# A change to a kernel

A Trainium2 kernel in Tile. Each change is traced through the code before it is run; then its result is given, and at the end why.

## The inputs

From the reference program:

~~~python
D_MODEL = 1024
BATCH = 1
SEQ = 512
DEPTH = 2
GRID_W = 64
CTX_LEN = 256
EPS = 1e-6
F_FLOOR = 1e-20
N_MOD = 6
HG_WIDTH = 512
HG_HEADS = 4
HG_DIM = HG_WIDTH // HG_HEADS
CHUNK = 16
SC_WIDTH = 512
SC_HALF = SC_WIDTH // 2
CONV_W = 3
IN_COLS = 5 * HG_WIDTH + 3 * SC_WIDTH
SPLITS = tuple(HG_WIDTH * i for i in range(1, 6)) + (5 * HG_WIDTH + SC_WIDTH, 5 * HG_WIDTH + 2 * SC_WIDTH)
PEER_HEADS = 8
PEER_QDIM = 256
PEER_HALF = PEER_QDIM // 2
N_KEYS = 128
N_EXPERTS = N_KEYS * N_KEYS
PEER_TOPK = 16
PEER_BLOCK = 128
kernel_name = 'hybrid_hgrn2_shortconv_peer_dit'
_drawn_inputs = setup_inputs
def setup_inputs(seed: int = 0) -> dict:
    key = jax.random.key(seed)
    ks = jax.random.split(key, 17)
    nrm = lambda k, shape, scale: jax.random.normal(k, shape, jnp.float32) * scale
    mix_w = HG_WIDTH + SC_WIDTH
    return {
        'x': nrm(ks[0], (BATCH, SEQ, D_MODEL), 1.0),
        'c': nrm(ks[1], (BATCH, D_MODEL), 1.0),
        'ctx': nrm(ks[2], (BATCH, CTX_LEN, D_MODEL), 1.0),
        'c_ctx': nrm(ks[3], (D_MODEL,), 1.0),
        'w_mod': nrm(ks[4], (DEPTH, D_MODEL, N_MOD * D_MODEL), 0.5 * D_MODEL ** -0.5),
        'b_mod': nrm(ks[5], (DEPTH, N_MOD * D_MODEL), 0.01),
        'norm1_g': 1.0 + nrm(ks[6], (DEPTH, D_MODEL), 0.1),
        'norm2_g': 1.0 + nrm(ks[7], (DEPTH, D_MODEL), 0.1),
        'w_in': nrm(ks[8], (DEPTH, D_MODEL, IN_COLS), D_MODEL ** -0.5),
        'conv_w': nrm(ks[9], (DEPTH, CONV_W, SC_WIDTH), CONV_W ** -0.5),
        'w_out': nrm(ks[10], (DEPTH, mix_w, D_MODEL), mix_w ** -0.5),
        'lb_logits': nrm(ks[11], (DEPTH, 2, HG_WIDTH), 0.5),
        'peer_wq': nrm(ks[12], (DEPTH, D_MODEL, PEER_HEADS * PEER_QDIM), D_MODEL ** -0.5),
        'peer_subkeys': nrm(ks[13], (DEPTH, PEER_HEADS, 2, N_KEYS, PEER_HALF), PEER_HALF ** -0.5),
        'peer_u': nrm(ks[14], (DEPTH, N_EXPERTS, D_MODEL), D_MODEL ** -0.5),
        'peer_v': nrm(ks[15], (DEPTH, N_EXPERTS, D_MODEL), PEER_HEADS ** -0.5),
        'final_g': 1.0 + nrm(ks[16], (D_MODEL,), 0.1),
    }
def setup_inputs(seed=0):
    import zlib
    import numpy as np
    out = dict(_drawn_inputs(seed))
    spreads = {}
    factors = {'ctx': 32.958, 'c_ctx': 21.648}
    for name, (base, spread) in spreads.items():
        noise = np.random.default_rng([zlib.crc32(name.encode()), seed]).standard_normal(out[name].shape)
        drawn = base * np.exp(spread * noise) if base else spread * noise
        out[name] = __import__('jax').numpy.asarray(drawn.astype(out[name].dtype))
    for name, factor in factors.items():
        out[name] = (out[name] * factor).astype(out[name].dtype)
    return out
~~~

## The kernel

This version passes the check below. Parts that the changes do not touch are left out, as marked.

~~~python
from contextlib import ExitStack
import numpy as np
import concourse.bass as bass
import concourse.tile as tile
from concourse import mybir
from concourse._compat import with_exitstack
F = mybir.dt.float32
R = mybir.dt.float32r
U8 = mybir.dt.uint8
U32 = mybir.dt.uint32
I32 = mybir.dt.int32
AF = mybir.ActivationFunctionType
OP = mybir.AluOpType
PSUM = bass.MemoryType.PSUM
DRAM = bass.MemoryType.DRAM
P = 128
KC = 8
TX = 512
TC = 256
T = TX + TC
NB = T // P
NCB = TC // P
HEADS = 4
PH = 8
TOPK = 16
NCAND = TOPK * TOPK // 2 + TOPK // 2
# ... lines 27 to 35 stand in the diff
    def at(self, k, lo, hi):
        return self.c[:, k, lo:hi] if hi <= TC else self.x[:, k, lo - TC:hi - TC]
class Kern:
    def __init__(self, ctx, tc, a):
        self.ctx, self.tc, self.nc, self.a = ctx, tc, tc.nc, a
        self.depth = a["w_in"].shape[0]
    def pool(self, name, bufs=1, space=None, stack=None, side=None):
        kw = {} if space is None else {"space": space}
        if side:
            kw["side"] = side
        if space != DRAM:
            kw["reuse_waits"] = "tile"
# ... lines 48 to 53 stand in the diff
        self.dram = self.pool("dram", space=DRAM)
        self.ident = c.tile([P, P], F, name="ident")
        nc.sync.dma_start(self.ident, a["ident"])
        self.ones = c.tile([P, 1], F, name="ones")
        nc.vector.memset(self.ones, 1.0)
        self.ones32 = c.tile([P, 32], F, name="ones32")
        nc.vector.memset(self.ones32, 1.0)
        self.selm = c.tile([P, P], F, name="selm")
        nc.vector.memset(self.selm, 0.0)
        self.selc = c.tile([P, 1], F, name="selc")
        nc.vector.memset(self.selc, 0.0)
        for q in range(0, P, 32):
            nc.vector.memset(self.selc[q:q + 1], 1.0)
            nc.vector.tensor_copy(self.selm[q:q + 2, 0:2], self.ident[0:2, 0:2])
        self.res = self.streams()
        L = self.depth
        condr = c.tile([P, KC, 2], F, name="condr")
# ... lines 71 to 77 stand in the diff
        self.bmod = c.tile([P, L, 48], F, name="bmod")
        nc.sync.dma_start(self.bmod, a["b_mod"])
        self.ng = c.tile([P, 2 * L + 1, KC], F, name="ng")
        nc.sync.dma_start(self.ng, a["gains"])
        self.cw = c.tile([P, L, 4, 3], F, name="cw")
# ... lines 83 to 94 left out
        for l in range(1, L):
            nc.vector.tensor_tensor(mx, mx, lg[:, l], op=OP.max)
        for l in range(L):
            nc.vector.tensor_tensor(lg[:, l], lg[:, l], mx, op=OP.subtract)
        nc.scalar.activation(lg, lg, AF.Exp)
        sm = c.tile([P, 8], F, name="sm")
        nc.vector.tensor_copy(sm, lg[:, 0])
        for l in range(1, L):
            nc.vector.tensor_tensor(sm, sm, lg[:, l], op=OP.add)
        nc.vector.reciprocal(sm, sm)
# ... lines 105 to 121 stand in the diff
        return Streams(self.cst.tile([P, KC, TC], F, name="resc", tag="resc", bufs=1),
                       self.cst.tile([P, KC, TX], F, name="resx", tag="resx", bufs=1))
    def bank(self, shape, name):
        self.turn += 1
        tag = self.banks[self.turn % len(self.banks)]
        return self.psum(shape, tag, 2 if tag == "ga" else 1, name)
    def mods(self, l, cols, pool, tag, bufs):
        nc = self.nc
        for ct in cols:
# ... lines 131 to 147 left out
            if g in (1, 4):
                n = 0 if g == 1 else 1
                s = self.scl[l][:, n, 2 * h:2 * h + 2]
                gb = self.ng[:, 2 * l + n, 2 * h:2 * h + 2].unsqueeze(2).to_broadcast([P, 2, 2])
# ... lines 152 to 158 left out
        nc.vector.tensor_scalar(v, st, scale, EPS, op0=OP.mult, op1=OP.add)
        nc.scalar.activation(s, v, AF.Ln)
        nc.scalar.activation(r, s, AF.Exp, scale=-0.5)
# ... lines 162 to 170 left out
    def norm_close(self, nm):
        t0, nt, pp = nm
# ... lines 173 to 175 left out
    def norm_add(self, nm, c):
        t0, nt, pp = nm
# ... lines 178 to 181 left out
    def norm_end(self, nm, name):
        nc = self.nc
        t0, nt, part = nm
        nb = nt // P
        st = self.psum([P, nb], self.stat, 1, "nst2")
        for b in range(nb):
            nc.tensor.matmul(st[:, b:b + 1], part[:, b * P:(b + 1) * P], self.selc, start=True, stop=True)
        r = self.rsqrt_rows(st, nb, 1.0 / (KC * P), name)
        rb = self.bank([P, nt], "rb")
        for b in range(nb):
            self.bcast_rows(r, b, rb[:, b * P:(b + 1) * P])
        return rb
    def norm_all(self, t0, nt):
        nm = self.norm_begin(t0, nt)
# ... lines 196 to 202 stand in the diff
        sh = self.mod[l][:, 3 * n * KC:(3 * n + 1) * KC, stream]
        sc = self.scl[l][:, n, :, stream]
        for c in range(KC):
            t = self.wp.tile([P, nt], F, name="nt", tag="sq", bufs=2)
            nc.vector.scalar_tensor_tensor(t, self.res.at(c, t0, t0 + nt), sc[:, c:c + 1], rb,
                                           op0=OP.mult, op1=OP.mult)
# ... lines 209 to 218 stand in the diff
                nc.scalar.activation(hi[:, c], hf, AF.Copy)
                nc.vector.tensor_tensor(lo[:, c], hf, hi[:, c].bitcast(F), op=OP.subtract)
            else:
# ... lines 222 to 228 stand in the diff
            nc.sync.dma_start(raw, src)
# ... lines 230 to 251 stand in the diff
    @staticmethod
    def parts(pt, with_c=True):
        out = [(pt[:, :TX], slice(TC, T))]
        if with_c:
            out.append((pt[:, TX:TX + TC], slice(0, TC)))
        return out
    def mixer(self, l):
        nc, a, tc = self.nc, self.a, self.tc
        last = l == self.depth - 1
        with ExitStack() as es:
            self.sm = self.pool(f"sm{l}", stack=es)
            hp = self.pool(f"h{l}", stack=es)
            self.gp = self.pool(f"gla{l}", stack=es)
            def hbuf(n):
# ... lines 266 to 292 stand in the diff
            self.res = self.streams()
            self.nms = (None if last else self.norm_begin(0, TC)), self.norm_begin(TC, TX)
            for c in range(KC):
                old = self.g("t", 3)
# ... lines 297 to 303 stand in the diff
                                                   op0=OP.mult, op1=OP.add)
                    self.norm_add(self.nms[1 - s], c)
            self.nms = [n and self.norm_close(n) for n in self.nms]
    def g(self, name, bufs=1, shape=None, dt=F):
        return self.gp.tile(shape or [P, T], dt, name=name, tag=name, bufs=bufs)
    def gla_in(self, l, h, wi, hx, hc, hcq):
        nc = self.nc
        pt = self.proj(wi[h], hx, hc)
        iv = self.g("iv")
        for src, sl in self.parts(pt):
            nc.scalar.activation(iv[:, sl], src, AF.Copy)
        v = self.to_rows(iv, "v", 2)
        P_, k_ = [], []
        for d in range(2):
# ... lines 318 to 335 stand in the diff
        q = self.g("q", 2)
        for src, sl in self.parts(pt, hcq is not None):
            nc.scalar.activation(q[:, sl], src, AF.Copy)
        return P_, k_, q, v
    def gla_gate(self, h, wi, hx, hcq):
# ... lines 341 to 349 stand in the diff
        out = self.g(name, bufs, [P, NB, P])
        for c0, n in ((0, NCB), (NCB, NB - NCB)):
            pt = self.bank([P, 512], "tr")
            for i in range(n):
                nc.tensor.transpose(pt[:, i * P:(i + 1) * P], src[:, (c0 + i) * P:(c0 + i + 1) * P], self.ident)
            nc.scalar.activation(out[:, c0:c0 + n].rearrange("p a b -> p (a b)"), pt[:, :n * P], AF.Copy)
        return out
    def gla(self, l, h, st, gate, last):
        nc = self.nc
        (pf, pb), (kf, kb), q, v = st
        q0 = TC if last else 0
        c0 = q0 // P
        groups = [(NCB, NB - NCB)] if last else [(0, NCB), (NCB, NB - NCB)]
        att = self.g("att")
        rf, rb = self.g("rf"), self.g("rb")
        def seg(x, m, lo=0):
            return x[:, lo:].rearrange("p (g two m) -> p g two m", two=2, m=m)
        def scores(qh, kh, lev):
            for ca, n in groups:
# ... lines 369 to 377 stand in the diff
        ks = self.g("kh", 2)
# ... lines 379 to 384 stand in the diff
            qh, kh = self.g("qh", 2), self.g("kh", 2)
            P_f, P_b = seg(pf, m), seg(pb, m)
            R_f, R_b = seg(rf, m), seg(rb, m)
            eq, ek = seg(qh, m, q0), seg(kh, m, q0)
            nc.scalar.activation(eq[:, :, 1], seg(pf, m, q0)[:, :, 1], AF.Exp)
            nc.scalar.activation(eq[:, :, 0], seg(pb, m, q0)[:, :, 0], AF.Exp)
            nc.vector.tensor_tensor(qh[:, q0:], qh[:, q0:], q[:, q0:], op=OP.mult)
            if m > 1:
                nc.scalar.activation(ek[:, :, 0], seg(rf, m, q0)[:, :, 0], AF.Exp)
                nc.scalar.activation(ek[:, :, 1], seg(rb, m, q0)[:, :, 1], AF.Exp)
                nc.vector.tensor_tensor(ek[:, :, 0], ek[:, :, 0], seg(kf, m, q0)[:, :, 0], op=OP.mult)
                nc.vector.tensor_tensor(ek[:, :, 1], ek[:, :, 1], seg(kb, m, q0)[:, :, 1], op=OP.mult)
# ... lines 397 to 399 left out
            scores(qh, kh, lev)
            G = T // (2 * m)
            pfl = P_f[:, :, 0, m - 1:m].to_broadcast([P, G, m])
            pfo = P_f[:, :, 1, m - 1:m].to_broadcast([P, G, m])
            pbe = P_b[:, :, 0, 0:1].to_broadcast([P, G, m])
# ... lines 405 to 416 stand in the diff
            lev += 1
        for P_ in (pf, pb):
            nc.scalar.activation(P_, P_, AF.Exp)
        states = []
        for d, (E, R_, k) in enumerate(((pf, rf, kf), (pb, rb, kb))):
            nc.scalar.activation(R_, R_, AF.Exp)
            nc.vector.tensor_tensor(R_, R_, k, op=OP.mult)
            ko = self.to_rows(R_, "qh", 2)
            S = self.g(f"S{d}", 1, [P, NB, P])
            order = list(range(NB)) if d == 0 else list(range(NCB))[::-1] + list(range(NCB, NB))[::-1]
# ... lines 427 to 439 left out
        gs = gate()
# ... lines 441 to 443 left out
        for gi, (ca, n) in enumerate(groups):
            pt = self.bank([P, 512], "o")
            for i in range(n):
                c = ca + i
                sl = slice(c * P, (c + 1) * P)
# ... lines 449 to 460 left out
        for ca, n in groups:
            pt = self.bank([P, 512], "orb")
            for i in range(n):
                self.bcast_rows(r, ca - c0 + i, pt[:, i * P:(i + 1) * P])
            tsl = slice(ca * P, (ca + n) * P)
            nc.vector.tensor_tensor(self.oc.at(h, tsl.start, tsl.stop), og[:, tsl], pt[:, :n * P], op=OP.mult)
    def conv(self, l, j, wi, hx, hcq, last):
# ... lines 468 to 480 stand in the diff
        def acc(d, s, i):
            nc.vector.scalar_tensor_tensor(d, s, w[i], d, op0=OP.mult, op1=OP.add)
        if wc:
            acc(o[:, 1:TC], u[:, 0:TC - 1], 0)
            acc(o[:, 0:TC - 1], u[:, 1:TC], 2)
        if j < 2:
            og = o[:, TC:].rearrange("p (r w) -> p r w", w=64)
            ug = u[:, TC:].rearrange("p (r w) -> p r w", w=64)
            acc(og[:, :, 1:], ug[:, :, :63], 0)
            acc(og[:, :, :63], ug[:, :, 1:], 2)
        else:
            acc(o[:, TC + 64:], u[:, TC:T - 64], 0)
            acc(o[:, TC:T - 64], u[:, TC + 64:], 2)
        pt = self.proj(wi[24 + j], hx, hcq)
        for src, sl in self.parts(pt, wc):
            nc.vector.tensor_tensor(self.oc.at(4 + j, sl.start, sl.stop), o[:, sl], src, op=OP.mult)
# ... lines 497 to 504 left out
    def top_bufs(self, pool, name):
        return [pool.tile([P, 2 * PH, TOPK], F, name=f"top{name}", tag=f"top{name}", bufs=1),
                pool.tile([P, 2 * PH, TOPK], U32, name=f"tix{name}", tag=f"tix{name}", bufs=1),
                pool.tile([P, PH, TOPK], F, name=f"ctop{name}", tag=f"ctop{name}", bufs=1),
                pool.tile([P, PH, TOPK], U32, name=f"cix{name}", tag=f"cix{name}", bufs=1)]
# ... lines 510 to 520 left out
    def select(self, pool, tb, nh):
        nc = self.nc
        top, tix, ctop, cix = tb
        S = PH * TOPK
# ... lines 525 to 544 left out
        for p in range(2):
            rf = rr[p].rearrange("p (a b) -> p a b", b=TOPK)
            ix = pool.tile([P, PH, TOPK], F, name="ix", tag=f"ix{p}", bufs=1)
            for h in range(0, PH, nh):
                full = [P, nh, TOPK, TOPK]
                oh = pool.tile(full, F, name="oh", tag="oh", bufs=1)
# ... lines 551 to 556 left out
        e = pool.tile([P, PH, TOPK], F, name="gate", tag="gate", bufs=1)
        nc.vector.tensor_tensor(e, ctop, ctop[:, :, 0:1].to_broadcast([P, PH, TOPK]), op=OP.subtract)
        nc.scalar.activation(e, e, AF.Exp)
        s = pool.tile([P, PH], F, name="gsum", tag="gsum", bufs=1)
        nc.vector.tensor_reduce(s, e, op=OP.add, axis=mybir.AxisListType.X)
        nc.vector.reciprocal(s, s)
        nc.vector.tensor_tensor(e, e, s.unsqueeze(2).to_broadcast([P, PH, TOPK]), op=OP.mult)
        return out[0], out[1], e.rearrange("p a b -> p (a b)")
# ... lines 565 to 631 stand in the diff
        for k, src in enumerate((i1, i2, gate)):
            pt = self.bank([P, P], "gtr")
            nc.tensor.transpose(pt, src, self.ident)
            t = kp.tile([P, P], F, name=f"gt{k}", tag=f"gt{k}", bufs=2)
            nc.scalar.activation(t, pt, AF.Copy)
            tr.append(t)
        t1, t2, tg = tr
        tn = kp.tile([P, P], F, name="gtn", tag="gtn", bufs=2)
        nc.scalar.activation(tn, tg, AF.Copy, scale=-1.0)
        for q in range(P // 32):
            stg = kp.tile([P, P, 32], F, name="stg", tag="big", bufs=2)
            for r in range(0, 32, 8):
                t0 = q * 32 + r
                A = kp.tile([P, 8, P], F, name="oA", tag="oA", bufs=2)
                B = kp.tile([P, 8, P], F, name="oB", tag="oB", bufs=2)
                full = [P, ND, P]
                nc.vector.tensor_tensor(B[:, :ND], t2[:, t0:t0 + ND].unsqueeze(2).to_broadcast(full),
                                        self.iota.unsqueeze(1).to_broadcast(full), op=OP.is_equal)
                for s in range(ND, 8):
                    t = t0 + s
                    nc.scalar.activation(B[:, s], self.iota, AF.Abs, scale=-1.0, bias=t2[:, t:t + 1])
                    nc.scalar.activation(B[:, s], B[:, s], AF.Relu, scale=tn[:, t:t + 1], bias=tg[:, t:t + 1])
                for s in range(ND):
                    t = t0 + s
                    nc.vector.tensor_scalar(A[:, s], self.iota, t1[:, t:t + 1], tg[:, t:t + 1],
                                            op0=OP.is_equal, op1=OP.mult)
                full = [P, 8 - ND, P]
                nc.vector.tensor_tensor(A[:, ND:], t1[:, t0 + ND:t0 + 8].unsqueeze(2).to_broadcast(full),
                                        self.iota.unsqueeze(1).to_broadcast(full), op=OP.is_equal)
# ... lines 661 to 681 stand in the diff
        for g in range(P // NG):
            ws = []
# ... lines 684 to 756 stand in the diff
            self.sm = self.pool("fsm", stack=es)
            rb = self.norm_end(self.norm_all(TC, TX), "f")
            for c in range(KC):
                o = self.sm.tile([P, TX], F, name="fo", tag="fo", bufs=3)
                nc.vector.scalar_tensor_tensor(o, self.res.x[:, c], self.ng[:, 2 * self.depth, c:c + 1], rb,
                                               op0=OP.mult, op1=OP.mult)
                nc.sync.dma_start(self.a["out"][:, c], o)
    def later(self, n):
        for l, ct in self.todo[:n]:
            self.mods(l, [ct], self.sm, "wmod", 2)
        del self.todo[:n]
# ... lines 768 to 773 stand in the diff
            self.stat = "mo" if l else "st"
            if l == 0:
                self.mods(l, range(8), self.wp, "wraw", 3)
            self.mixer(l)
            self.tap(f"mix{l}")
            self.banks = ["ga", "ga", "mo"]
            self.stat = "st"
# ... lines 781 to 793 left out
def arrays_of(x, c, ctx, c_ctx, w_mod, b_mod, norm1_g, norm2_g, w_in, conv_w, w_out,
              lb_logits, peer_wq, peer_subkeys, peer_u, peer_v, final_g):
    L = w_in.shape[0]
# ... lines 797 to 799 left out
    d = {
# ... lines 801 to 806 left out
        "w_mod": w_mod.reshape(L, KC, P, 24, 256).transpose(0, 3, 2, 1, 4),
        "b_mod": b_mod.reshape(L, 48, P).transpose(2, 0, 1),
        "gains": gains.reshape(2 * L + 1, KC, P).transpose(2, 0, 1),
        "w_in": _tiles(w_in),
        "conv_w": conv_w.reshape(L, 3, 4, P).transpose(3, 0, 2, 1),
        "w_out": _tiles(w_out),
        "lb_logits": lb_logits.reshape(L, 8, P).transpose(2, 0, 1),
        "wq": _tiles(peer_wq),
        "subkeys": peer_subkeys.reshape(L, 2 * PH, P, P).transpose(0, 3, 1, 2),
# ... lines 816 to 823 stand in the diff
    from concourse.bass_utils import run_bass_kernel_spmd
    arrays = arrays_of(**{k: np.asarray(v) for k, v in inputs.items()})
    nc = bacc.Bacc("TRN2", target_bir_lowering=False, num_devices=1)
    aps = {k: nc.dram_tensor("in_" + k, v.shape, mybir.dt.from_np(v.dtype), kind="ExternalInput").ap()
           for k, v in arrays.items()}
    aps["out"] = nc.dram_tensor("out_0", (P, KC, TX), F, kind="ExternalOutput").ap()
    with tile.TileContext(nc, schedule_with_timeline_sim=True) as tc:
        kernel_body(tc, aps)
    r = run_bass_kernel_spmd(nc, [{"in_" + k: v for k, v in arrays.items()}], core_ids=[0])
    o = r.results[0]["out_0"]
    return np.ascontiguousarray(o.transpose(2, 1, 0).reshape(1, TX, KC * P))
~~~

## The check

Each version is built for the chip and then run in the instruction-level simulator with its race detector on. The run must end, and the outputs must be finite and agree with the reference within bounds. A version can fail by a data race, a semaphore race, a deadlock, NaN or inf, wrong values, a read of memory that it has not written, or a refusal by the build. The simulator fills memory that was never written with NaN and refuses most reads of bytes that still belong to an earlier tile. Tile gives a tile its slot at its first write; tiles of one tag take their slots in the order in which the code first writes them, while other ready work may be reordered; a deadlock over slots is found when the kernel is built. The race detector takes semaphore waits and drains, with what follows from them, as order. Queue order serves between TensorE's matmuls and transposes, except in the row-tile case below; on another engine it does not order a compute instruction's write after an earlier compute instruction's read, whatever the distance. It also counts as data races, when nothing orders them, two engines on one PSUM bank and 32-partition quadrant, reads included; two matmuls from different row tiles of one tiling mode into one bank and quadrant; and two Pool instructions in which different Q7 cores both read or both write the same 16 partitions, the cores being counted from each operand's start partition. A wait on an engine's compute instruction covers its earlier compute instructions. Most reads of SBUF or PSUM bytes last written under another tensor's name are refused, padding included.

## Change 1, to the kernel above

~~~diff
--- before.py
+++ after.py
@@ -27,9 +27,14 @@
 NEG = -3.0e38
 EPS = 1e-6
 TINY = 2.0 ** -60
+HUGE = 1.0e37
 WPRIO = 300
-AHEAD = 20
+AHEAD = 22
 ND = 5
+LATE = 0
+HOLD = 2
+LASTK = [4, 5, 6, 7, 0, 1, 2, 3]
+POOL_LO = True
 class Streams:
     def __init__(self, c, x):
         self.c, self.x = c, x
@@ -48,6 +53,7 @@
         return (stack or self.ctx).enter_context(self.tc.tile_pool(name=name, bufs=bufs, **kw))
     def setup(self):
         nc, a = self.nc, self.a
+        self.tables()
         c = self.cst = self.pool("cst")
         self.ps = self.pool("ps", space=PSUM)
         self.turn = 0
@@ -71,7 +77,10 @@
         nc.sync.dma_start(condr, a["cond"])
         self.cond = c.tile([P, KC, 32], F, name="cond")
         nc.vector.memset(self.cond, 0.0)
-        nc.scalar.activation(self.cond[:, :, 0:2], condr, AF.Silu)
+        e, r = self.cond[:, :, 2:4], self.cond[:, :, 4:6]
+        nc.scalar.activation(e, condr, AF.Exp, scale=-1.0)
+        self.neg_recip1(e, e, r)
+        nc.vector.scalar_tensor_tensor(self.cond[:, :, 0:2], r, -1.0, condr, op0=OP.mult, op1=OP.mult)
         for t0, nt, src in ((0, TC, "ctx"), (TC, TX, "x")):
             for c0 in range(0, KC, 4):
                 nc.sync.dma_start((self.res.x if t0 else self.res.c)[:, c0:c0 + 4], a[src][:, c0:c0 + 4])
@@ -105,17 +114,29 @@
         for l in range(L):
             nc.vector.tensor_tensor(lg[:, l], lg[:, l], sm, op=OP.mult)
         self.lb = c.tile([P, L, 8], F, name="lb")
-        self.oml = c.tile([P, L, 8], F, name="oml")
+        self.noml = c.tile([P, L, 8], F, name="noml")
         cum = c.tile([P, 8], F, name="cum")
         nc.vector.tensor_copy(cum, lg[:, 0])
         for l in range(L):
             if l:
                 nc.vector.tensor_tensor(cum, cum, lg[:, l], op=OP.add)
             nc.vector.tensor_tensor(self.lb[:, l], cum, lg[:, 0], op=OP.subtract)
-        nc.vector.tensor_scalar(self.oml, self.lb, -1.0, 1.0, op0=OP.mult, op1=OP.add)
+        nc.vector.tensor_scalar(self.noml, self.lb, 1.0, None, op0=OP.subtract)
         self.mod = [c.tile([P, 48, 2], F, name=f"mod{l}") for l in range(L)]
         self.scl = [c.tile([P, 2, KC, 2], F, name=f"scl{l}") for l in range(L)]
         self.wp = self.pool("wp")
+    def tables(self, *after):
+        with ExitStack() as es:
+            for ins in after:
+                es.enter_context(self.tc.issue_after(ins))
+            self.nc.scalar.preload_act_table_set("natural_log_exp_and_others")
+    def neg_recip1(self, e, a, r):
+        nc = self.nc
+        nc.vector.tensor_scalar(e, e, HUGE, None, op0=OP.min)
+        nc.scalar.activation(r, e, AF.Ln, bias=1.0)
+        nc.scalar.activation(r, r, AF.Exp, scale=-1.0)
+        nc.vector.scalar_tensor_tensor(a, e, 1.0, r, op0=OP.add, op1=OP.mult)
+        nc.vector.scalar_tensor_tensor(r, a, 2.0, r, op0=OP.subtract, op1=OP.mult)
     def psum(self, shape, tag, bufs, name=None):
         return self.ps.tile(shape, F, name=name or tag, tag=tag, bufs=bufs)
     def streams(self):
@@ -196,7 +217,7 @@
         for c in range(KC):
             self.norm_add(nm, c)
         return self.norm_close(nm)
-    def norm_mod(self, nm, l, n, stream, hi, lo, hd=None):
+    def norm_mod(self, nm, l, n, stream, hi, lo, hd=None, b0=0):
         nc = self.nc
         t0, nt = nm[:2]
         rb = self.norm_end(nm, f"n{n}")
@@ -209,10 +230,11 @@
             if hd is not None:
                 hf = self.sm.tile([P, nt], F, name="hf", tag="hf", bufs=1)
                 nc.scalar.activation(hf, t, AF.Identity, bias=sh[:, c:c + 1])
-                pt = self.bank([P, nt], "htp")
-                for b in range(nt // P):
-                    nc.tensor.transpose(pt[:, b * P:(b + 1) * P], hf[:, b * P:(b + 1) * P], self.ident)
-                ht = self.sm.tile([P, nt], F, name="ht", tag="ht", bufs=1)
+                ng = nt - b0 * P
+                pt = self.psum([P, ng], self.stat, 1, "htp")
+                for b in range(nt // P - b0):
+                    nc.tensor.transpose(pt[:, b * P:(b + 1) * P], hf[:, (b0 + b) * P:(b0 + b + 1) * P], self.ident)
+                ht = self.sm.tile([P, ng], F, name="ht", tag="ht", bufs=1)
                 nc.scalar.activation(ht, pt, AF.Copy)
                 nc.sync.dma_start(hd[:, :, c * P:(c + 1) * P].rearrange("b p d -> p b d"),
                                   ht.rearrange("p (b d) -> p b d", d=P))
@@ -222,7 +244,7 @@
                 nc.scalar.activation(hi[:, c], t, AF.Identity, bias=sh[:, c:c + 1])
                 nc.vector.scalar_tensor_tensor(lo[:, c], t, sh[:, c:c + 1], hi[:, c].bitcast(F),
                                                op0=OP.add, op1=OP.subtract)
-    def weights(self, src):
+    def weights(self, src, eng=None):
         nc = self.nc
         with self.tc.high_priority(offset=WPRIO):
             raw = self.wp.tile([P, KC, P], F, name="wraw", tag="wraw", bufs=3)
@@ -230,22 +252,22 @@
             hi = self.wp.tile([P, KC, P], R, name="whi", tag="whi", bufs=3)
             nc.scalar.activation(hi, raw, AF.Copy)
             lo = self.wp.tile([P, KC, P], R, name="wlo", tag="wlo", bufs=3)
-            nc.vector.tensor_tensor(lo, raw, hi.bitcast(F), op=OP.subtract)
+            (eng or nc.vector).tensor_tensor(lo, raw, hi.bitcast(F), op=OP.subtract)
         return hi, lo
-    def mm3(self, out, w, a, n_out=None):
+    def mm3(self, out, w, a, n=None, order=range(KC)):
         nc = self.nc
         (wh, wl), (ah, al) = w, a
-        for k in range(KC):
-            nc.tensor.matmul(out, wh[:, k], ah[:, k], start=k == 0, stop=False)
-            nc.tensor.matmul(out, wh[:, k], al[:, k], start=False, stop=False)
-            nc.tensor.matmul(out, wl[:, k], ah[:, k], start=False, stop=k == KC - 1)
-    def proj(self, src, hx, hc):
+        for i, k in enumerate(order):
+            nc.tensor.matmul(out, wh[:, k], ah[:, k, :n], start=i == 0, stop=False)
+            nc.tensor.matmul(out, wh[:, k], al[:, k, :n], start=False, stop=False)
+            self.mm = nc.tensor.matmul(out, wl[:, k], ah[:, k, :n], start=False, stop=i == KC - 1)
+    def proj(self, src, hx, hc, order=range(KC)):
         w = self.weights(src)
         pt = self.psum([P, 1024], "pj", 2)
         if hx is not None:
-            self.mm3(pt[:, :TX], w, hx)
+            self.mm3(pt[:, :TX], w, hx, order=order)
         if hc is not None:
-            self.mm3(pt[:, TX:TX + TC], w, hc)
+            self.mm3(pt[:, TX:TX + TC], w, hc, order=order)
         if self.todo:
             self.later(2)
         return pt
@@ -266,27 +288,33 @@
                 return [hp.tile([P, KC, n], R, name=f"h{n}{i}", tag=f"h{n}{i}", bufs=1) for i in "hl"]
             hc, hx = hbuf(TC), hbuf(TX)
             nmc, nmx = self.nms
+            if l:
+                self.tables(*self.gelus)
             self.norm_mod(nmx or self.norm_all(TC, TX), l, 0, 0, *hx)
-            self.norm_mod(nmc or self.norm_all(0, TC), l, 0, 1, *hc)
+            if not last:
+                self.norm_mod(nmc or self.norm_all(0, TC), l, 0, 1, *hc)
             oc = self.oc = self.streams()
             hcq = None if last else hc
             wi = a["w_in"][l]
             if last:
-                for h in range(HEADS):
-                    self.conv(l, h, wi, hx, hcq, last)
+                self.norm_mod(self.norm_all(0, TC), l, 0, 1, *hc)
             st = self.gla_in(l, 0, wi, hx, hc, hcq)
             for h in range(HEADS):
                 self.gla(l, h, st, lambda: self.gla_gate(h, wi, hx, hcq), last)
                 if h + 1 < HEADS:
                     st = self.gla_in(l, h + 1, wi, hx, hc, hcq)
-                if not last:
+                if not last or h < HEADS - HOLD:
                     self.conv(l, h, wi, hx, hcq, last)
+            if last:
+                with tc.issue_after(self.first):
+                    for h in range(HEADS - HOLD, HEADS):
+                        self.conv(l, h, wi, hx, hcq, last)
             oh = [None, None]
             for s, (n, t0) in enumerate(((TX, TC), (TC, 0))):
                 if s == 1 and last:
                     break
                 oh[s] = hbuf(n)
-                for c in [4, 5, 6, 7, 0, 1, 2, 3]:
+                for c in LASTK:
                     nc.scalar.activation(oh[s][0][:, c], oc.at(c, t0, t0 + n), AF.Copy)
                     nc.vector.tensor_tensor(oh[s][1][:, c], oc.at(c, t0, t0 + n),
                                             oh[s][0][:, c].bitcast(F), op=OP.subtract)
@@ -297,7 +325,7 @@
                 nc.sync.dma_start(old[:, TC:], a["x"][:, c] if l == 0 else self.xd[:, c])
                 if not last:
                     nc.sync.dma_start(old[:, :TC], a["ctx"][:, c])
-                pt = self.proj(a["w_out"][l, c], oh[0], oh[1])
+                pt = self.proj(a["w_out"][l, c], oh[0], oh[1], LASTK)
                 for s, (src, sl) in enumerate(self.parts(pt, not last)):
                     g1 = self.mod[l][:, 2 * KC + c, s:s + 1]
                     nc.vector.scalar_tensor_tensor(self.res.at(c, sl.start, sl.stop), src, g1, old[:, sl],
@@ -318,18 +346,18 @@
             pt = self.proj(wi[4 + 4 * d + h], hx, hc)
             f, k = self.g(f"P{d}", 2), self.g(f"k{d}", 2)
             for src, sl in self.parts(pt):
-                nc.scalar.activation(f[:, sl], src, AF.Sigmoid)
-                nc.scalar.activation(k[:, sl], src, AF.Sigmoid, scale=-1.0)
+                nc.scalar.activation(k[:, sl], src, AF.Exp, scale=-1.0)
             lb = self.lb[:, l, 4 * d + h:4 * d + h + 1]
-            om = self.oml[:, l, 4 * d + h:4 * d + h + 1]
-            nc.vector.tensor_scalar(k, k, om, None, op0=OP.mult)
-            nc.vector.tensor_scalar(f, f, om, lb, op0=OP.mult, op1=OP.add)
+            nom = self.noml[:, l, 4 * d + h:4 * d + h + 1]
             lo = self.g("t", 3)
+            self.neg_recip1(k, lo, f)
+            nc.vector.scalar_tensor_tensor(k, k, nom, f, op0=OP.mult, op1=OP.mult)
+            nc.scalar.activation(f, f, AF.Identity, scale=nom, bias=lb)
             nc.vector.tensor_scalar(lo, f, 1e-20, TINY, op0=OP.max, op1=OP.min)
             nc.vector.tensor_scalar(f, f, TINY, None, op0=OP.max)
             nc.scalar.activation(f, f, AF.Ln)
             nc.scalar.activation(lo, lo, AF.Ln, scale=1.0 / TINY)
-            nc.vector.tensor_tensor(f, f, lo, op=OP.add)
+            nc.gpsimd.tensor_tensor(f, f, lo, op=OP.add)
             P_.append(f)
             k_.append(k)
         pt = self.proj(wi[12 + h], hx, hcq)
@@ -341,9 +369,11 @@
         nc = self.nc
         pt = self.proj(wi[16 + h], hx, hcq)
         gs = self.g("gs")
+        r = self.g("t", 3)
         for src, sl in self.parts(pt, hcq is not None):
-            nc.scalar.activation(gs[:, sl], src, AF.Sigmoid)
-            nc.vector.tensor_tensor(gs[:, sl], gs[:, sl], src, op=OP.mult)
+            nc.scalar.activation(gs[:, sl], src, AF.Exp, scale=-1.0)
+            self.neg_recip1(gs[:, sl], gs[:, sl], r[:, sl])
+            nc.vector.scalar_tensor_tensor(gs[:, sl], r[:, sl], -1.0, src, op0=OP.mult, op1=OP.mult)
         return gs
     def to_rows(self, src, name, bufs):
         nc = self.nc
@@ -369,9 +399,7 @@
                 pt = self.bank([P, 512], "sc")
                 for i in range(n):
                     sl = slice((ca + i) * P, (ca + i + 1) * P)
-                    nc.tensor.matmul(pt[:, i * P:(i + 1) * P], kh[:, sl], qh[:, sl], start=True, stop=True)
-                for i in range(n):
-                    pass
+                    self.mm = nc.tensor.matmul(pt[:, i * P:(i + 1) * P], kh[:, sl], qh[:, sl], start=True, stop=True)
                 mk = self.mask[:, lev].unsqueeze(1).to_broadcast([P, n, P])
                 dst = att[:, ca * P:(ca + n) * P].rearrange("p (a b) -> p a b", b=P)
                 nc.vector.copy_predicated(dst, mk, pt[:, :n * P].rearrange("p (a b) -> p a b", b=P))
@@ -379,6 +407,7 @@
         nc.vector.tensor_tensor(ks[:, q0:], kf[:, q0:], kb[:, q0:], op=OP.add)
         nc.gpsimd.memset(att, 0.0)
         scores(q, ks, 0)
+        self.first = self.mm.ins
         m = 1
         lev = 1
         while m < P:
@@ -405,12 +434,12 @@
             pbo = P_b[:, :, 1, 0:1].to_broadcast([P, G, m])
             if m == 1:
                 nc.vector.tensor_copy(R_f[:, :, 0], pfo)
-                nc.vector.memset(R_f[:, :, 1], 0.0)
+                nc.gpsimd.memset(R_f[:, :, 1], 0.0)
                 nc.vector.tensor_copy(R_b[:, :, 1], pbe)
-                nc.vector.memset(R_b[:, :, 0], 0.0)
+                nc.gpsimd.memset(R_b[:, :, 0], 0.0)
             else:
-                nc.vector.tensor_tensor(R_f[:, :, 0], R_f[:, :, 0], pfo, op=OP.add)
-                nc.vector.tensor_tensor(R_b[:, :, 1], R_b[:, :, 1], pbe, op=OP.add)
+                nc.gpsimd.tensor_tensor(R_f[:, :, 0], R_f[:, :, 0], pfo, op=OP.add)
+                nc.gpsimd.tensor_tensor(R_b[:, :, 1], R_b[:, :, 1], pbe, op=OP.add)
             nc.vector.tensor_tensor(P_f[:, :, 1], P_f[:, :, 1], pfl, op=OP.add)
             nc.vector.tensor_tensor(P_b[:, :, 0], P_b[:, :, 0], pbo, op=OP.add)
             m *= 2
@@ -468,13 +497,14 @@
         nc = self.nc
         wc = not last
         pt = self.proj(wi[20 + j], hx, hcq)
-        u = self.g("t", 3)
+        tmp = ("cv", 2) if last else ("t", 3)
+        u = self.g(*tmp)
         for src, sl in self.parts(pt, wc):
             nc.scalar.activation(u[:, sl], src, AF.Copy)
         pt = self.proj(wi[28 + j], hx, hcq)
         for src, sl in self.parts(pt, wc):
             nc.vector.tensor_tensor(u[:, sl], u[:, sl], src, op=OP.mult)
-        o = self.g("t", 3)
+        o = self.g(*tmp)
         w = [self.cw[:, l, j, i:i + 1] for i in range(3)]
         q0 = TC if last else 0
         nc.vector.tensor_scalar(o[:, q0:], u[:, q0:], w[1], None, op0=OP.mult)
@@ -565,67 +595,80 @@
     def peer(self, l):
         nc, a, tc = self.nc, self.a, self.tc
         last = l == self.depth - 1
+        gb = [NB - 1] if last else list(range(NCB))
+        db = [b for b in range(NCB, NB) if b not in gb]
+        nt = len(db) * P
         with ExitStack() as es:
             dr = self.pool(f"dr{l}", stack=es, space=DRAM)
-            gd = dr.tile([P // 4, P, TX // 32, 4, 32], F, name="gd")
+            gd = dr.tile([P // 4, P, nt // 32, 4, 32], F, name="gd")
+            ad = dr.tile([AHEAD, P, 2, nt], F, name="ad")
+            hd = dr.tile([len(gb), P, KC * P], F, name="hd")
+            sd = dr.tile([len(gb), PH, P, 2, P], F, name="sd")
             hp = self.pool(f"ph{l}", stack=es)
             ap = self.pool(f"pa{l}", stack=es)
-            if not last:
-                hd = dr.tile([NCB, P, KC * P], F, name="hd")
-                sd = dr.tile([NCB, PH, P, 2, P], F, name="sd")
             hx = [hp.tile([P, KC, TX], R, name=f"hx{i}") for i in "hl"]
+            early = 0 if last else 1
+            picks = [[hp.tile([P, PH * TOPK], dt, name=f"pick{n}{b}") for n, dt in (("i", I32), ("g", F))] for b in gb]
             with ExitStack() as es2:
                 kp = self.pool(f"pk{l}", stack=es2)
                 self.sm = kp
                 hc = None
-                if not last:
+                nmc, nmx = self.nms
+                self.nms = None, None
+                if last:
+                    self.norm_mod(nmx, l, 1, 0, *hx, hd=hd, b0=NB - NCB - 1)
+                else:
                     hcb = kp.tile([P, 2, KC, TC], R, name="hcb", tag="big", bufs=2)
                     hc = [hcb[:, 0], hcb[:, 1]]
-                nmc, nmx = self.nms
-                self.nms = None, None
-                self.norm_mod(nmx, l, 1, 0, *hx)
-                if not last:
+                    self.norm_mod(nmx, l, 1, 0, *hx)
                     self.norm_mod(nmc, l, 1, 1, *hc, hd=hd)
-                tbs = [self.top_bufs(kp, b) for b in range(NCB, NB)]
+                tbs = {b: self.top_bufs(kp, b) for b in gb[:early] + db}
                 for i in range(2 * PH):
                     sk = kp.tile([P, P], F, name="sk", tag="sk", bufs=3)
                     nc.sync.dma_start(sk, a["subkeys"][l, :, i])
                     pt = self.proj(a["wq"][l, i], hx, hc)
-                    qr = kp.tile([P, T], F, name="qr", tag="qr", bufs=2)
+                    qr = kp.tile([P, T], F, name="qr", tag="oA", bufs=2)
                     for src, sl in self.parts(pt, not last):
                         nc.scalar.activation(qr[:, sl], src, AF.Copy)
-                    sc = kp.tile([P, NB, P], F, name="sc", tag="sc", bufs=2)
+                    sc = kp.tile([P, NB, P], F, name="sc", tag="oB", bufs=2)
                     for ca, n in ([] if last else [(0, NCB)]) + [(NCB, NB - NCB)]:
                         pt = self.bank([P, 512], "scp")
                         for j in range(n):
                             nc.tensor.matmul(pt[:, j * P:(j + 1) * P], qr[:, (ca + j) * P:(ca + j + 1) * P], sk,
                                              start=True, stop=True)
                         nc.scalar.activation(sc[:, ca:ca + n].rearrange("p a b -> p (a b)"), pt[:, :n * P], AF.Copy)
-                    if not last:
-                        nc.sync.dma_start(sd[:, i // 2, :, i % 2].rearrange("b p k -> p b k"), sc[:, :NCB])
-                    for tb, b in zip(tbs, range(NCB, NB)):
+                    nc.sync.dma_start(sd[:, i // 2, :, i % 2].rearrange("b p k -> p b k"), sc[:, gb[0]:gb[-1] + 1])
+                    for b, tb in tbs.items():
                         self.top16(kp, tb[0][:, i], tb[1][:, i], sc[:, b], P)
                     if i % 2:
-                        for tb in tbs:
+                        for tb in tbs.values():
                             self.top_pairs(kp, tb, i // 2)
-                ad = dr.tile([AHEAD, P, 2, TX], F, name="ad")
-                def ahead(q):
-                    n = (NB - NCB) * P // 32
-                    for i in range(q * AHEAD // n, (q + 1) * AHEAD // n):
-                        A = self.experts_in(l, ap, hx, i)
-                        nc.sync.dma_start(ad[i], A)
-                for n, tb in enumerate(tbs):
-                    self.gates(kp, gd, n, ahead, *self.select(kp, tb, 4))
+                def ahead(q, mm):
+                    n, m = nt // 32, AHEAD - LATE
+                    def pairs(lo, hi):
+                        for i in range(lo, hi):
+                            A = self.experts_in(l, ap, hx, i, nt)
+                            nc.sync.dma_start(ad[i], A)
+                    pairs(q * m // n, (q + 1) * m // n)
+                    if q == n - 1:
+                        with tc.issue_after(mm.ins):
+                            pairs(m, AHEAD)
+                for n, b in enumerate(db):
+                    self.gates(kp, gd, n, ahead, *self.select(kp, tbs[b], 4))
+                    if n == 0:
+                        for k in range(early):
+                            self.pick(kp, tbs[gb[k]], 4, *picks[k])
             with ExitStack() as es2:
-                if not last:
-                    cp = self.pool(f"pc{l}", stack=es2, side="right")
-                self.dense(l, es2, ap, gd, ad, hx)
+                cp = self.pool(f"pc{l}", stack=es2, side="right")
+                self.dense(l, es2, ap, gd, ad, hx, nt)
                 if not last:
                     self.xd = self.dram.tile([P, KC, TX], F, name="xd")
                     for c in range(KC):
                         nc.sync.dma_start(self.xd[:, c], self.res.x[:, c])
-                    for b in range(NCB):
-                        self.ctx_block(l, cp, b, hd, sd)
+                for n, b in enumerate(gb):
+                    if n >= early:
+                        self.late_top(cp, sd[n], *picks[n])
+                    self.gather_block(l, cp, b, hd[n], *picks[n])
     def gates(self, kp, gd, n, ahead, i1, i2, gate):
         nc = self.nc
         tr = []
@@ -661,21 +704,21 @@
                 for s4 in range(0, 8, 4):
                     pt = self.bank([P, 4, P], "gps")
                     for s in range(4):
-                        nc.tensor.matmul(pt[:, s], B[:, s4 + s], A[:, s4 + s], start=True, stop=True)
+                        mm = nc.tensor.matmul(pt[:, s], B[:, s4 + s], A[:, s4 + s], start=True, stop=True)
                     nc.scalar.activation(stg[:, :, r + s4:r + s4 + 4], pt.rearrange("p t i -> p i t"), AF.Copy)
             nc.sync.dma_start(gd[:, :, n * 4 + q].rearrange("g p i t -> p g (i t)"),
                               stg.rearrange("p (g i) t -> p g (i t)", i=4))
-            ahead(n * 4 + q)
-    def experts_in(self, l, ap, hx, jp):
-        nc = self.nc
-        pt = self.psum([P, 1024], "pj", 2, "p1")
+            ahead(n * 4 + q, mm)
+    def experts_in(self, l, ap, hx, jp, nt):
+        nc = self.nc
+        pt = self.psum([P, 2, 512], "pj", 2, "p1")
         for t in range(2):
             w = self.weights(self.a["ut"][l, 2 * jp + t])
-            self.mm3(pt[:, t * TX:(t + 1) * TX], w, hx)
-        A = ap.tile([P, 2, TX], F, name="A", tag="A", bufs=3)
-        nc.scalar.activation(A.rearrange("p a b -> p (a b)"), pt, AF.Gelu)
+            self.mm3(pt[:, t, :nt], w, hx, nt)
+        A = ap.tile([P, 2, nt], F, name="A", tag="A", bufs=3)
+        self.gelus[0] = nc.scalar.activation(A, pt[:, :, :nt], AF.Gelu).ins
         return A
-    def dense(self, l, es, ap, gd, ad, hx):
+    def dense(self, l, es, ap, gd, ad, hx, nt):
         nc, a = self.nc, self.a
         dp = self.pool(f"pd{l}", stack=es)
         NG = 8
@@ -684,73 +727,78 @@
             for jp in range(NG // 2):
                 j = g * NG + 2 * jp
                 if j % 4 == 0:
-                    gt = dp.tile([P, TX // 32, 4, 32], F, name="gt", tag="gt", bufs=2)
+                    gt = dp.tile([P, nt // 32, 4, 32], F, name="gt", tag="gt", bufs=2)
                     nc.sync.dma_start(gt.rearrange("p c i t -> p (c i t)"), gd[j // 4].rearrange("p c i t -> p (c i t)"))
                 if j // 2 < AHEAD:
-                    A = ap.tile([P, 2, TX], F, name="A", tag="A", bufs=3)
+                    A = ap.tile([P, 2, nt], F, name="A", tag="A", bufs=3)
                     nc.sync.dma_start(A, ad[j // 2])
                 else:
-                    A = self.experts_in(l, ap, hx, j // 2)
+                    A = self.experts_in(l, ap, hx, j // 2, nt)
                 for t in range(2):
                     av = A[:, t].rearrange("p (c t) -> p c t", t=32)
                     nc.vector.tensor_tensor(av, av, gt[:, :, j % 4 + t, :], op=OP.mult)
-                wh = dp.tile([P, 2, TX], R, name="Wh", tag="Wh", bufs=NG // 2)
-                wl = dp.tile([P, 2, TX], R, name="Wl", tag="Wl", bufs=NG // 2)
+                wh = dp.tile([P, 2, nt], R, name="Wh", tag="Wh", bufs=NG // 2)
+                wl = dp.tile([P, 2, nt], R, name="Wl", tag="Wl", bufs=NG // 2)
                 nc.scalar.activation(wh, A, AF.Copy)
                 nc.vector.tensor_tensor(wl, A, wh.bitcast(F), op=OP.subtract)
                 ws.append((wh, wl))
             for c in range(KC):
-                hi, lo = self.weights(a["vt"][l, c, g])
-                pt = self.bank([P, TX], "p2")
+                hi, lo = self.weights(a["vt"][l, c, g], nc.gpsimd if c % 2 and POOL_LO else None)
+                pt = self.bank([P, nt], "p2")
                 for j in range(NG):
                     wh, wl = (x[:, j % 2] for x in ws[j // 2])
                     nc.tensor.matmul(pt, hi[:, j], wh, start=j == 0, stop=False)
                     nc.tensor.matmul(pt, hi[:, j], wl, start=False, stop=False)
                     nc.tensor.matmul(pt, lo[:, j], wh, start=False, stop=j == NG - 1)
-                dst = self.res.x[:, c]
+                dst = self.res.x[:, c, :nt]
                 nc.vector.scalar_tensor_tensor(dst, pt, self.mod[l][:, 5 * KC + c, 0:1], dst, op0=OP.mult, op1=OP.add)
-    def ctx_block(self, l, cp, b, hd, sd):
-        nc, a = self.nc, self.a
+    def pick(self, pool, tb, nh, eidx, gate):
+        nc = self.nc
+        i1, i2, g = self.select(pool, tb, nh)
+        nc.vector.scalar_tensor_tensor(i1, i1, 128.0, i2, op0=OP.mult, op1=OP.add)
+        nc.vector.tensor_copy(eidx, i1)
+        nc.vector.tensor_copy(gate, g)
+    def late_top(self, cp, sd, eidx, gate):
+        nc = self.nc
         tb = self.top_bufs(cp, "c")
         for h in range(PH):
             sc = cp.tile([P, 2, P], F, name="csc", tag="csc", bufs=2)
-            nc.sync.dma_start(sc, sd[b, h])
+            nc.sync.dma_start(sc, sd[h])
             for p in range(2):
                 self.top16(cp, tb[0][:, 2 * h + p], tb[1][:, 2 * h + p], sc[:, p], P)
             self.top_pairs(cp, tb, h)
-        i1, i2, gate = self.select(cp, tb, 2)
-        nc.vector.scalar_tensor_tensor(i1, i1, 128.0, i2, op0=OP.mult, op1=OP.add)
-        eidx = cp.tile([P, PH * TOPK], I32, name="eidx", tag="eidx", bufs=1)
-        nc.vector.tensor_copy(eidx, i1)
+        self.pick(cp, tb, 2, eidx, gate)
+    def gather_block(self, l, cp, b, hd, eidx, gate):
+        nc, a = self.nc, self.a
+        S = PH * TOPK
         htok = cp.tile([P, KC * P], F, name="htok", tag="htok", bufs=1)
-        nc.sync.dma_start(htok, hd[b])
+        nc.sync.dma_start(htok, hd)
         acc = cp.tile([P, KC * P], F, name="acc", tag="acc", bufs=1)
         def fetch(src, e):
             t = cp.tile([P, KC * P], F, name="gr", tag="gr", bufs=4)
             nc.gpsimd.indirect_dma_start(out=t, out_offset=None, in_=src,
                                          in_offset=bass.IndirectOffsetOnAxis(ap=eidx[:, e:e + 1], axis=0))
             return t
-        for h in range(PH):
-            act = cp.tile([P, TOPK], F, name="act", tag="act", bufs=2)
-            for s in range(TOPK):
-                u = fetch(a["u0"], h * TOPK + s)
-                nc.vector.scalar_tensor_tensor(u, u, 1.0, htok, op0=OP.mult, op1=OP.mult,
-                                               accum_out=act[:, s:s + 1])
-            w = cp.tile([P, TOPK], F, name="gw", tag="gw", bufs=2)
-            nc.scalar.activation(w, act, AF.Gelu)
-            nc.vector.tensor_tensor(w, w, gate[:, h * TOPK:(h + 1) * TOPK], op=OP.mult)
-            for s in range(TOPK):
-                v = fetch(a["v0"], h * TOPK + s)
-                if h + s == 0:
-                    nc.vector.tensor_scalar(acc, v, w[:, s:s + 1], None, op0=OP.mult)
-                else:
-                    nc.vector.scalar_tensor_tensor(acc, v, w[:, s:s + 1], acc, op0=OP.mult, op1=OP.add)
+        act = cp.tile([P, S], F, name="act", tag="act", bufs=1)
+        for e in range(S):
+            u = fetch(a[f"u{l}"], e)
+            nc.vector.scalar_tensor_tensor(u, u, 1.0, htok, op0=OP.mult, op1=OP.mult, accum_out=act[:, e:e + 1])
+        w = cp.tile([P, S], F, name="gw", tag="gw", bufs=1)
+        self.gelus[1] = nc.scalar.activation(w, act, AF.Gelu).ins
+        nc.vector.tensor_tensor(w, w, gate, op=OP.mult)
+        for e in range(S):
+            v = fetch(a[f"v{l}"], e)
+            if e == 0:
+                nc.vector.tensor_scalar(acc, v, w[:, e:e + 1], None, op0=OP.mult)
+            else:
+                nc.vector.scalar_tensor_tensor(acc, v, w[:, e:e + 1], acc, op0=OP.mult, op1=OP.add)
+        s = 1 if b < NCB else 0
         with self.tc.high_priority():
             for c in range(KC):
                 pt = self.psum([P, P], "st", 1, "accT")
                 nc.tensor.transpose(pt, acc[:, c * P:(c + 1) * P], self.ident)
                 dst = self.res.at(c, b * P, (b + 1) * P)
-                nc.vector.scalar_tensor_tensor(dst, pt, self.mod[l][:, 5 * KC + c, 1:2], dst, op0=OP.mult, op1=OP.add)
+                nc.vector.scalar_tensor_tensor(dst, pt, self.mod[l][:, 5 * KC + c, s:s + 1], dst, op0=OP.mult, op1=OP.add)
     def final(self):
         nc = self.nc
         with ExitStack() as es:
@@ -768,6 +816,7 @@
     def run(self):
         self.setup()
         self.nms = None, None
+        self.gelus = [None, None]
         self.todo = [(l, ct) for l in range(self.depth) for ct in range(8 if l == 0 else 0, 24)]
         for l in range(self.depth):
             self.banks = ["ga"]
@@ -816,8 +865,9 @@
     }
     d["ut"] = peer_u.reshape(L, P, P, KC, P).transpose(0, 1, 4, 3, 2)
     d["vt"] = peer_v.reshape(L, P // 8, 8, P, KC, P).transpose(0, 4, 1, 3, 2, 5)
-    d["u0"] = peer_u[0]
-    d["v0"] = peer_v[0]
+    for l in range(L):
+        d[f"u{l}"] = peer_u[l]
+        d[f"v{l}"] = peer_v[l]
     return {k: np.ascontiguousarray(v) for k, v in d.items()}
 def kernel(**inputs):
     import concourse.bacc as bacc
~~~

### Trace

1. Hunks in order.
- Constants: `HUGE = 1.0e37`, `AHEAD` 22, `LATE = 0`, `HOLD = 2`, `LASTK`, `POOL_LO`.
- `setup`: calls `tables()`; the Silu of `condr` becomes Exp, `neg_recip1` and a multiply, with scratch `cond[:, :, 2:6]`.
- `oml` becomes `noml = lb - 1`; new `tables`, `neg_recip1`.
- `norm_mod`: `b0`; `htp` moves to tag `self.stat`.
- `weights`, `mm3`, `proj`: engine choice, width `n`, k order.
- `mixer`: conv heads reordered in the last layer, two under `issue_after`.
- `gla_in`, `gla_gate`: Sigmoid replaced by Exp and `neg_recip1`; tag `t` (3 slots).
- `gla`: memsets and adds on `rf`, `rb` move to GpSimd.
- `conv`: tag `cv` (2 slots) when last.
- `peer`: `gb`, `db`, `nt`, `picks`; `qr`, `sc` join tags `oA`, `oB`.
- `experts_in`, `dense`: width `nt`; `wlo` on GpSimd for odd `c`.
- `pick`, `late_top`, `gather_block`; inputs `u{l}`, `v{l}`.

2. Scale of the conditioning input. `setup_inputs` multiplies `c_ctx` by 21.648, so its 1024 values are normal with spread 21.6. `condr` is `[P, KC, 2]`, which holds `c` and `c_ctx`. The packing lines of `"cond"` are left out.

`activation(e, condr, AF.Exp, scale=-1.0)` forms exp(-x).
- fp32 overflow needs x < -88.7, that is 4.10 spreads. The tail is about 2e-5 per element, so about 2% over 1024 elements.
- x < -44.4 gives e > 2^64, about 1.8e19. That is 2.05 spreads, tail about 0.02, so about 20 elements.
- The expected minimum is near -3.2 spreads, x about -70, e about 2.5e30.

3. `neg_recip1(e, e, r)` by hand, taking Ln as exact.
- `tensor_scalar(e, e, HUGE, op0=min)` clamps, so an inf becomes 1e37.
- `activation(r, e, AF.Ln, bias=1.0)` gives ln(1+e); the next Exp gives r = 1/(1+e).
- `a = (e+1)*r`, about 1. With `a` aliasing `e`, `e` is not read again.
- `r = (a-2)*r`, one Newton step, about -1/(1+e).
- `cond = r * -1 * condr = x*sigmoid(x)`.

For x = -70: ln = 70, r = 4e-31, a about 1, silu about -2.8e-29. For the clamp: ln(1e37) = 85.2, r = 1e-37, which is a normal fp32. The algebra is right.

4. Is Ln valid on these arguments? The Trainium skill, "ScalarE activation tables: per-element evaluation and per-set limits", states that a function covers a contiguous range of binades, and that inputs at or above the high threshold take a saturation cubic instead. For Ln's threshold the Trainium skill does not say.

The kernel's own lines give evidence. `gla_in` never hands Ln a value below `TINY = 2.0 ** -60`: it takes `max(f, TINY)` for one Ln, and rescales the part between 1e-20 and `TINY` by `1.0 / TINY` for a second Ln. 1e-20 is about 2^-66.4. That split has a purpose only if Ln's usable range ends somewhere between 2^-66 and 2^-60, which points to a range of about 2^-64 to 2^64.

The new clamp is 1e37, about 2^123, so it does not hold the argument under 2^64. Step 2 puts about 20 elements of the `c_ctx` column above 2^64. With an unscaled `c_ctx` the argument would stay under e^5.

5. What follows if the upper limit mirrors the lower one. Each case for those elements:
- Ln returns NaN: `r`, `a`, `cond[:, :, 1]` are NaN. The matmuls of `mods` are left out, but `cond` is their input, so all of stream 1 of `mod[l]` goes NaN, then `hc`, the GLA states, and `x`.
- Ln saturates near 44.4: r = 5e-20. For e = 2.5e30, a = 1.3e11 and r = (a-2)*r = 7e-9, negligible. For e = 1e37, a = 5e17 and r = 0.03. This case stays finite and mostly harmless.
- Ln returns a small or negative value: r is of order 1 or larger, a about 1e30, and `(a-2)*r` is huge or inf. It overflows in the later squares of the norm.

Two of three cases end non-finite, on every schedule.

6. Scratch in `cond[:, :, 2:6]`. These columns were zero and now hold `a` (about 1) and `r`. The memset writes all 32 columns first, so no unwritten read arises. `mod[l]` is `[P, 48, 2]` and `selm` holds the identity only in `[q:q + 2, 0:2]`, zeros elsewhere. Finite scratch times zero vanishes, but a NaN there would spread to stream 0 as well. The lines that use the columns are left out.

7. `gla_in`. `k = exp(-z)`, then `f = -sigmoid(z)`. `k*nom*f = e*(1-lb)*sigmoid(z) = (1-lb)*sigmoid(-z)`, the old value. `f*nom + lb = (1-lb)*sigmoid(z) + lb`, also the old value. `lo` is written as `a`, then overwritten. For the context stream, silu(`c_ctx`) has rms near 15; with `w_mod` at 0.5/32 the modulation has spread about 7.6, `hc` rms about 10, so z has spread about 10. Over 256 × 1024 values the minimum is near -4.5 spreads, about -45 to -50, so Ln again sees values around 2^64. In `gla_gate`, `q0 = 0` for layer 0 and both parts are written; the aliasing matches step 3.

8. Tags. In `conv`, `u` and `o` are both live: 2 tiles, `cv` has 2 slots; the next head's `u` waits for releases that depend only on the earlier head. Held heads 2 and 3 follow `self.first`, a matmul of head 3's `gla`, which does not depend on them. `cv` adds 2 × 3072 bytes; the total cannot be formed. In layer 1 `nms` was reset to `None, None` by `peer`, so `norm_all(0, TC)` matches the old call. `oh = hbuf(n)` still waits for the last conv's reads of `hx`, which need no `oh`.

9. `peer` indices.
- Layer 0: `gb = [0, 1]`, `db = [2..5]`, `nt = 512`, `early = 1`; `tbs` keys 0, 2..5; `sc[:, 0:2]` is written. `pick` fills `picks[0]`, `late_top` fills `picks[1]` from `sd[1]`.
- Layer 1: `gb = [5]`, `db = [2, 3, 4]`, `nt = 384`. `b0 = 3` gives `ng = 128`, transposing `hf[:, 384:512]`, block 5. `sd` takes `sc[:, 5:6]`. `gather_block` uses `s = 0` and `res.at(c, 640, 768) = x[:, c, 384:512]`, disjoint from the dense `x[:, c, :384]`.
- `ahead`: n = 12, q = 0 gives 0..0, q = 11 gives 20..21; all 22 `ad` rows get written. `pairs(22, 22)` is empty.
- `pj` as `[P, 2, 512]`: each half is one bank, and Gelu reads only `:nt`.
- `qr` needs 3072 bytes and `sc` 3072, under the 4096 of `oA`, `oB`.

10. GpSimd moves. `f`, `lo`, `rf`, `rb`, `raw`, `hi` are SBUF tiles starting at partition 0 over 128 partitions, so each core keeps its own 16. `wlo` has dtype `R` as output on GpSimd; the Trainium skill does not say whether that is refused. `mm3` sets `start` on `i == 0`, correct for `LASTK`.

11. Weighing. The index, slot and bank checks close. Open items are a build refusal (the `R` output on GpSimd, space), the 2% Exp overflow, and Ln on arguments up to 1e30 in `setup`. The last is met on every schedule, arises from the scaled `c_ctx`, and the kernel's `TINY` split indicates a limited Ln range that `HUGE` exceeds. The upper limit is inferred, not printed, so a pass stays plausible. The forecast is non-finite values starting at the Ln in `neg_recip1`.

Verdict before the run: it produces NaN or inf (chance of passing: 36 in 100).

### Result

The version was refused by the build.

~~~text
AssertionError: Valid range for Ln on the Scalar Engine is [-1.8446744073709552e19, 1.8446744073709552e19], got 1.7629859e22
~~~

## Trying a fix

Step 4 found this fault: `HUGE = 1.0e37` in `neg_recip1` lets Ln see 1.7629859e22, above the message's 1.8446744073709552e19, which is 2^64. One repair is to keep 1 + e within that bound; the one constant serves all three callers: `setup`, `gla_in` and `gla_gate`.

~~~diff
--- before.py
+++ after.py
@@ -28,5 +28,5 @@
 EPS = 1e-6
 TINY = 2.0 ** -60
-HUGE = 1.0e37
+HUGE = 1.0e19
 WPRIO = 300
 AHEAD = 22
~~~

With e at most 1e19, 1 + e stays below 1.8446744e19 at every caller. The SiLU tail shrinks to x times 1e-19, negligible. In `gla_in`, f cannot fall below about 1e-19 where lb is 0, against the floor 1e-20: a decay tiny either way, and k stays near 1 - lb. The refusal may hide others: SBUF space, the `R` output on GpSimd, slot waits, or an Exp that reaches inf before the clamp. A pass is more likely than not. Chance of passing: 77 in 100.

The patched version passed the check.

The run confirms that the limit of Ln was the fault met and that bounding e cures it for the check; the patched version was not run on a chip. The GpSimd moves stay. Given up is e between 1e19 and 1e37. "The SiLU tail shrinks" is false: for inputs below about -43.7, 1/(1+e) is held at 1e-19, above its true value. The `OP.min` line could carry the smaller bound instead.

## Why change 1 failed

The rule comes from the message: Ln on ScalarE accepts only arguments from -2^64 to 2^64. In the earlier kernel Silu and Sigmoid stood in place of this Ln, and the Ln arguments of `gla_in` stay at or below 1: f is first held at or below about 1, and `lo` is capped at `TINY` before `scale=1.0 / TINY`.

On a chip. The message does not say what a chip does with such an argument. The build refuses this version, so no program exists and nothing reaches a chip.

The trace in hindsight. Steps 2 to 4 reached the right line and limit: "it does not hold the argument under 2^64". Step 5 went wrong. "Each case for those elements" lists NaN, saturation and a wrong value, all assuming that the Ln is carried out on an out-of-range argument. A refusal of the operand was not listed.

Step 4's route to the limit is not borne out: the range in the message has no lower cut near 2^-64 and admits 1e-20, so this rule does not explain the `TINY` split in `gla_in`.

Step 11 then filed "a build refusal" only under "the `R` output on GpSimd, space". Its forecast of non-finite values was wrong, although it named the right Ln. The patched version keeps that GpSimd write and the scratch in `cond[:, :, 2:6]` from step 6, and it passed, so neither is a fault for the check. The message names no call, so it does not show whether `setup`, `gla_in` or `gla_gate` was refused.

To carry over. When Sigmoid or Silu is rebuilt from Exp and Ln, work out the largest Ln argument from the input scaling and the clamp, and compare it with 2^64. The check refuses an argument beyond that; it does not pass it on as NaN.
